# A change to a kernel

A Trainium2 kernel in Tile. Each change is traced through the code before it is run; then its result is given, and at the end why.

## The inputs

From the reference program:

~~~python
D_MODEL = 2048
BATCH = 1
SEQ = 256
DEPTH = 1
DEC_BATCH = 8
DEC_SEQ = 8
PAST_LEN = 2048
PAGE_SIZE = 128
D_A = D_MODEL
D_B = D_MODEL
CONV_A_WIDTH = 3
CONV_B_WIDTH = 31
D_FF = ((8 * D_MODEL // 3 + 255) // 256) * 256
RMS_EPS = 1e-6
LN_EPS = 1e-5
IN_SPLITS = [D_A, 2 * D_A, 3 * D_A, 3 * D_A + D_B, 3 * D_A + 2 * D_B, 3 * D_A + 2 * D_B + D_MODEL]
N_IN = 3 * D_A + 2 * D_B + 2 * D_MODEL
kernel_name = "hybrid_shortconv_conformerconv_decode_step"
_drawn_inputs = setup_inputs
def setup_inputs(seed: int = 0) -> dict:
    key = jax.random.key(seed)
    ks = jax.random.split(key, 20)
    f32 = jnp.float32
    nrm = lambda k, shape, scale: jax.random.normal(k, shape, f32) * scale
    return {
        "x_prompt": nrm(ks[0], (BATCH, SEQ, D_MODEL), 1.0),
        "x_sample": nrm(ks[1], (DEC_BATCH, DEC_SEQ, D_MODEL), 1.0),
        "state_conv_a": nrm(ks[2], (DEPTH, DEC_BATCH, CONV_A_WIDTH - 1, D_A), 0.5),
        "state_conv_b": nrm(ks[3], (DEPTH, DEC_BATCH, CONV_B_WIDTH - 1, D_B), 0.5),
        "norm_mix_g": 1.0 + nrm(ks[4], (DEPTH, D_MODEL), 0.02),
        "w_in": nrm(ks[5], (DEPTH, D_MODEL, N_IN), D_MODEL ** -0.5),
        "conv_a_w": nrm(ks[6], (DEPTH, CONV_A_WIDTH, D_A), CONV_A_WIDTH ** -0.5),
        "w_out_a": nrm(ks[7], (DEPTH, D_A, D_MODEL), D_A ** -0.5),
        "conv_b_w": nrm(ks[8], (DEPTH, CONV_B_WIDTH, D_B), CONV_B_WIDTH ** -0.5),
        "conv_b_bias": nrm(ks[9], (DEPTH, D_B), 0.02),
        "ln_b_g": 1.0 + nrm(ks[10], (DEPTH, D_B), 0.02),
        "ln_b_b": nrm(ks[11], (DEPTH, D_B), 0.02),
        "w_out_b": nrm(ks[12], (DEPTH, D_B, D_MODEL), D_B ** -0.5),
        "w_o": nrm(ks[13], (DEPTH, D_MODEL, D_MODEL), D_MODEL ** -0.5),
        "norm_ffn_g": 1.0 + nrm(ks[14], (DEPTH, D_MODEL), 0.02),
        "w_gate": nrm(ks[15], (DEPTH, D_MODEL, D_FF), D_MODEL ** -0.5),
        "w_up": nrm(ks[16], (DEPTH, D_MODEL, D_FF), D_MODEL ** -0.5),
        "w_down": nrm(ks[17], (DEPTH, D_FF, D_MODEL), D_FF ** -0.5),
        "final_norm_g": 1.0 + nrm(ks[18], (D_MODEL,), 0.02),
    }
def setup_inputs(seed=0):
    import zlib
    import numpy as np
    out = dict(_drawn_inputs(seed))
    spreads = {}
    factors = {'conv_b_bias': 4.284,
     'ln_b_g': 7.909,
     'ln_b_b': 8.0,
     'norm_ffn_g': 4.273,
     'final_norm_g': 2.845}
    for name, (base, spread) in spreads.items():
        noise = np.random.default_rng([zlib.crc32(name.encode()), seed]).standard_normal(out[name].shape)
        drawn = base * np.exp(spread * noise) if base else spread * noise
        out[name] = __import__('jax').numpy.asarray(drawn.astype(out[name].dtype))
    for name, factor in factors.items():
        out[name] = (out[name] * factor).astype(out[name].dtype)
    return out
~~~

## The kernel

This version passes the check below.

~~~python
from contextlib import ExitStack
import concourse.bass as bass
import concourse.tile as tile
from concourse import mybir
from concourse.masks import make_identity
from concourse._compat import with_exitstack
F32 = mybir.dt.float32
F32R = mybir.dt.float32r
I32 = mybir.dt.int32
AF = mybir.ActivationFunctionType
ALU = mybir.AluOpType
PSUM = bass.MemoryType.PSUM
P = 128
D = 2048
NC = D // P
T = 320
TP = 256
SB, SS = 8, 8
TS = SB * SS
WA, WB = 3, 31
DFF = 5632
NF = DFF // P
RMS_EPS = 1e-6
LN_EPS = 1e-5
KP = 4
NB = 256
RAW_BUFS = 5
SPL_BUFS = 3
SLOTS = 100
DMA_AHEAD = 4
SPL_AHEAD = 2
@with_exitstack
def trunk_kernel(ctx: ExitStack, tc: tile.TileContext, a):
    nc = tc.nc
    ve, ac, te = nc.vector, nc.scalar, nc.tensor
    const = ctx.enter_context(tc.tile_pool(name="const", bufs=1))
    io = ctx.enter_context(tc.tile_pool(name="io", bufs=3))
    wp = ctx.enter_context(tc.tile_pool(name="wp", bufs=SPL_BUFS))
    cp = ctx.enter_context(tc.tile_pool(name="cp", bufs=SLOTS))
    sm = ctx.enter_context(tc.tile_pool(name="sm", bufs=1))
    ps_acc = ctx.enter_context(tc.tile_pool(name="ps_acc", bufs=6, space=PSUM))
    ps_t = ctx.enter_context(tc.tile_pool(name="ps_t", bufs=2, space=PSUM))
    uid = [0]
    def nm(s):
        uid[0] += 1
        return f"{s}_{uid[0]}"
    def slot(s, dt=F32, shape=(P, T)):
        return cp.tile(list(shape), dt, tag="c", name=nm(s))
    def iot(s, rows=P):
        return io.tile([rows, D], F32, tag="io", name=nm(s))
    def pst(s, shape=(P, 512)):
        return ps_t.tile(list(shape), F32, tag="t", name=nm(s))
    xv = [a["x_prompt"][0, 0:P], a["x_prompt"][0, P:TP], a["x_sample"].rearrange("b t d -> (b t) d")]
    blk = [(0, P), (P, P), (2 * P, TS)]
    HD = D // 2
    xt = [iot("xt") for _ in range(3)]
    def load_x(half):
        hs = slice(half * HD, (half + 1) * HD)
        for i in range(3):
            nc.sync.dma_start(out=xt[i][: blk[i][1], hs], in_=xv[i][:, hs])
    grow = const.tile([NC, P], F32, name="grow")
    nc.scalar.dma_start(out=grow, in_=a["norm_mix_g"].rearrange("o (c p) -> (o c) p", p=P))
    load_x(0)
    ident = const.tile([P, P], F32, name="ident")
    make_identity(nc, ident)
    ones = const.tile([P, P], F32, name="ones")
    nc.gpsimd.memset(ones, 1.0)
    warm = const.tile([P, 1], F32, name="warm")
    ac.activation(out=warm, in_=ones[:, 0:1], func=AF.Sigmoid)
    gmix = const.tile([P, NC], F32, name="gmix")
    pp = pst("pp")
    te.transpose(out=pp[:, 0:NC], in_=grow, identity=ident[:NC, :NC])
    ve.tensor_copy(out=gmix, in_=pp[:, 0:NC])
    prow = const.tile([P, 5, P], F32, name="prow")
    prm = const.tile([P, 5 * P], F32, name="prm")
    def load_params():
        r0 = 16
        for n, rows in (("norm_ffn_g", 16), ("conv_b_bias", 16), ("ln_b_g", 16), ("ln_b_b", 16)):
            nc.sync.dma_start(out=prow[r0 : r0 + rows, 0, :], in_=a[n].rearrange("o (c p) -> (o c) p", p=P))
            r0 += rows
        nc.sync.dma_start(out=prow[0:16, 0, :], in_=a["final_norm_g"].rearrange("(c p) -> c p", p=P))
        nc.sync.dma_start(out=prow[80:128, 0, :], in_=a["conv_a_w"].rearrange("o j (c p) -> (o j c) p", p=P))
        cbv = a["conv_b_w"].rearrange("o j (c p) -> (o j c) p", p=P)
        nc.sync.dma_start(out=prow[:, 1:4, :], in_=cbv[0:384].rearrange("(t q) p -> q t p", q=P))
        nc.sync.dma_start(out=prow[0:112, 4, :], in_=cbv[384:496])
        pp = pst("pp")
        for t in range(4):
            te.transpose(out=pp[:, t * P : (t + 1) * P], in_=prow[:, t, :], identity=ident)
        ve.tensor_copy(out=prm[:, 0:512], in_=pp)
        pp = pst("pp")
        te.transpose(out=pp[:, 0:112], in_=prow[0:112, 4, :], identity=ident[:112, :112])
        ve.tensor_copy(out=prm[:, 512:624], in_=pp[:, 0:112])
    def col(i):
        return prm[:, i : i + 1]
    g_mix = lambda c: gmix[:, c : c + 1]
    g_fin = lambda c: col(c)
    g_ffn = lambda c: col(16 + c)
    b_cb = lambda c: col(32 + c)
    g_ln = lambda c: col(48 + c)
    b_ln = lambda c: col(64 + c)
    w_ca = lambda j, c: col(80 + j * 16 + c)
    w_cb = lambda j, c: col(128 + j * 16 + c)
    pieces = []
    units = []
    def unit(w, n0, k0, nk, acts, post):
        u = {"post": post, "acts": acts, "nk": nk, "pieces": []}
        for k in range(0, nk, KP):
            q = {"w": w, "n0": n0, "k0": k0 + k, "ka": k, "n": min(KP, nk - k)}
            u["pieces"].append(len(pieces))
            pieces.append(q)
        units.append(u)
    nload = [0]
    nsplit = [0]
    def load_to(i):
        while nload[0] <= min(i, len(pieces) - 1):
            q = pieces[nload[0]]
            n = q["n"]
            r = wp.tile([P, KP, NB], F32, tag="raw", bufs=RAW_BUFS, name=nm("raw"))
            nc.sync.dma_start(
                out=r[:, :n, :],
                in_=q["w"][q["k0"] * P : (q["k0"] + n) * P, q["n0"] : q["n0"] + NB].rearrange("(k p) n -> p k n", p=P),
            )
            q["raw"] = r
            nload[0] += 1
    def split_to(i):
        while nsplit[0] <= min(i, len(pieces) - 1):
            q = pieces[nsplit[0]]
            load_to(nsplit[0])
            n = q["n"]
            h = wp.tile([P, KP, NB], F32R, tag="whi", name=nm("whi"))
            l = wp.tile([P, KP, NB], F32R, tag="wlo", name=nm("wlo"))
            ac.copy(out=h[:, :n, :], in_=q["raw"][:, :n, :])
            ve.tensor_tensor(out=l[:, :n, :], in0=q["raw"][:, :n, :], in1=h[:, :n, :].bitcast(F32), op=ALU.subtract)
            q["hi"], q["lo"] = h, l
            nsplit[0] += 1
    bg = []
    def pump(us):
        while bg and us > 0:
            c, f = bg.pop(0)
            f()
            us -= c
    def drain():
        pump(1e9)
    def run(u, budget, pre=None, ahead=SPL_AHEAD, outer=False):
        acc = [ps_acc.tile([P, 512], F32, tag="acc", name=nm("acc")) for _ in range(2)]
        hi, lo = u["acts"]()
        nk = u["nk"]
        def prod(q, k, j):
            kk = q["ka"] + k
            wh = q["hi"][:, k, j * P : (j + 1) * P]
            wl = q["lo"][:, k, j * P : (j + 1) * P]
            o = acc[j][:, :T]
            te.matmul(o, wh, hi[kk], start=(kk == 0), stop=False)
            te.matmul(o, wh, lo[kk], start=False, stop=False)
            te.matmul(o, wl, hi[kk], start=False, stop=(kk == nk - 1))
        for n, pi in enumerate(u["pieces"]):
            load_to(pi + DMA_AHEAD)
            if pre:
                pre(n)
            split_to(pi + ahead)
            q = pieces[pi]
            if not outer:
                for k in range(q["n"]):
                    for j in range(2):
                        prod(q, k, j)
            pump(budget)
        if outer:
            for j in range(2):
                for pi in u["pieces"]:
                    for k in range(pieces[pi]["n"]):
                        prod(pieces[pi], k, j)
                u["post"](acc, j)
        else:
            u["post"](acc)
    def hilo(val, s):
        h = slot(s + "h", F32R)
        l = slot(s + "l", F32R)
        ac.copy(out=h, in_=val)
        ve.tensor_tensor(out=l, in0=val, in1=h.bitcast(F32), op=ALU.subtract)
        return h, l
    def rsqrt(v, y, t, shape):
        s = tuple(slice(0, x) for x in shape)
        vv, yy, tt = v[s], y[s], t[s]
        ve.tensor_scalar(out=tt.bitcast(I32), in0=vv.bitcast(I32), scalar1=1, scalar2=None, op0=ALU.logical_shift_right)
        ve.tensor_scalar(
            out=yy.bitcast(I32), in0=tt.bitcast(I32), scalar1=-1.0, scalar2=float(0x5F3759DF), op0=ALU.mult, op1=ALU.add
        )
        for _ in range(3):
            ve.tensor_tensor(out=tt, in0=yy, in1=vv, op=ALU.mult)
            ve.scalar_tensor_tensor(out=tt, in0=tt, scalar=-0.5, in1=yy, op0=ALU.mult, op1=ALU.mult)
            ve.scalar_tensor_tensor(out=yy, in0=tt, scalar=1.5, in1=yy, op0=ALU.add, op1=ALU.mult)
    def csum(dst, src, c):
        if c == 0:
            ve.tensor_copy(out=dst, in_=src)
        else:
            ve.tensor_tensor(out=dst, in0=dst, in1=src, op=ALU.add)
    xs = tc.dram_tile([NC, P, T], F32, name="x_scratch")
    ss = sm.tile([P, 3], F32, name="ss")
    ss2 = sm.tile([P, 3], F32, name="ss2")
    rst = sm.tile([P, 3], F32, name="rst")
    rtmp = sm.tile([P, 3], F32, name="rtmp")
    rb = sm.tile([P, T], F32, name="rb")
    ve.memset(ss, 1.0)
    ve.memset(ss2, 1.0)
    xc = [None] * NC
    r_hi, r_lo = [None] * NC, [None] * NC
    h_hi, h_lo = [None] * NC, [None] * NC
    def x_chunk(c):
        px = ps_acc.tile([P, 512], F32, tag="acc", name=nm("px"))
        for i, (t0, n) in enumerate(blk):
            te.transpose(out=px[:, t0 : t0 + n], in_=xt[i][:n, c * P : (c + 1) * P], identity=ident[:n, :n])
        r_hi[c] = slot("rh", F32R)
        r_lo[c] = slot("rl", F32R)
        ac.activation(out=r_hi[c], in_=px[:, :T], func=AF.Copy, scale=g_mix(c))
        ve.scalar_tensor_tensor(
            out=r_lo[c], in0=px[:, :T], scalar=g_mix(c), in1=r_hi[c].bitcast(F32), op0=ALU.mult, op1=ALU.subtract
        )
        xc[c] = slot("xc")
        if c % 2:
            ve.tensor_copy(out=xc[c], in_=px[:, :T])
        else:
            ac.copy(out=xc[c], in_=px[:, :T])
    def x_stat():
        for i, (_, n) in enumerate(blk):
            j1 = wp.tile([P, HD], F32, tag="raw", bufs=RAW_BUFS, name=nm("junk"))
            j2 = wp.tile([P, HD], F32, tag="raw", bufs=RAW_BUFS, name=nm("junk"))
            ac.activation(out=j1[:n, :], in_=xt[i][:n, 0:HD], func=AF.Square, accum_out=ss[:n, i : i + 1])
            ve.scalar_tensor_tensor(
                out=j2[:n, :], in0=xt[i][:n, HD:D], scalar=1.0, in1=xt[i][:n, HD:D],
                op0=ALU.mult, op1=ALU.mult, accum_out=ss2[:n, i : i + 1],
            )
        ve.tensor_tensor(out=ss, in0=ss, in1=ss2, op=ALU.add)
        ve.tensor_scalar(out=ss, in0=ss, scalar1=1.0 / D, scalar2=RMS_EPS, op0=ALU.mult, op1=ALU.add)
        rsqrt(ss, rst, rtmp, (P, 3))
        rps = pst("rps")
        for i, (t0, n) in enumerate(blk):
            dg = slot("dg", shape=(P, P))
            ve.tensor_scalar(out=dg[:n, :n], in0=ident[:n, :n], scalar1=rst[:n, i : i + 1], scalar2=None, op0=ALU.mult)
            te.matmul(rps[:, t0 : t0 + n], ones[:n, :], dg[:n, :n], start=(i == 0), stop=(i == 2), skip_group_check=True)
        ve.tensor_copy(out=rb, in_=rps[:, :T])
    def x_norm(c):
        nc.sync.dma_start(out=xs[c], in_=xc[c])
        hr = slot("hr")
        ve.scalar_tensor_tensor(out=hr, in0=xc[c], scalar=g_mix(c), in1=rb, op0=ALU.mult, op1=ALU.mult)
        h_hi[c], h_lo[c] = hilo(hr, "h")
    acts_r = lambda: (r_hi, r_lo)
    acts_h = lambda: (h_hi, h_lo)
    lnacc = sm.tile([P, T], F32, name="lnacc")
    stb = []
    def load_states():
        sbv = a["state_conv_b"].rearrange("o b j d -> (o b j) d")
        for i in range(2):
            t = iot("stb", 120)
            nc.sync.dma_start(out=t, in_=sbv[i * 120 : (i + 1) * 120])
            stb.append(t)
    def states_through():
        nc.sync.dma_start(out=a["new_b_s"][0, :, 0 : WB - 1 - SS, :], in_=a["state_conv_b"][0, :, SS : WB - 1, :])
    w_in = a["w_in"][0]
    O_B, O_C, O_V, O_GA, O_GB, O_SA, O_SB = (i * D for i in range(7))
    cb = [None] * NC
    sg = {}
    ex = [None] * NC
    def conv_b_tasks(c, up, ext):
        tasks = []
        def first():
            cb[c] = slot("cb")
            ac.activation(out=cb[c], in_=up, func=AF.Identity, scale=w_cb(WB - 1, c), bias=b_cb(c))
        def tap(j):
            s = WB - 1 - j
            o = cb[c][:, s:TP]
            ve.scalar_tensor_tensor(out=o, in0=up[:, 0 : TP - s], scalar=w_cb(j, c), in1=o, op0=ALU.mult, op1=ALU.add)
            o = cb[c][:, TP:T].rearrange("p (b t) -> p b t", b=SB)
            ve.scalar_tensor_tensor(out=o, in0=ext[:, :, j : j + SS], scalar=w_cb(j, c), in1=o, op0=ALU.mult, op1=ALU.add)
        tasks.append((0.1, first))
        for j in range(WB - 2, -1, -1):
            tasks.append((0.45, lambda j=j: tap(j)))
        tasks.append((0.4, lambda: csum(lnacc, cb[c], c)))
        return tasks
    def post_gb(b, raw):
        def f(acc):
            if b == 0:
                x_stat()
                load_states()
                load_params()
            for j in range(2):
                s = slot("sg")
                if raw:
                    ve.tensor_tensor(out=s, in0=acc[j][:, :T], in1=rb, op=ALU.mult)
                    ac.activation(out=s, in_=s, func=AF.Sigmoid)
                else:
                    ac.activation(out=s, in_=acc[j][:, :T], func=AF.Sigmoid)
                sg[2 * b + j] = s
                c = 2 * b + j
                pt = pst("sT")
                for i in range(2):
                    te.transpose(out=pt[:, i * 120 : (i + 1) * 120], in_=stb[i][:, c * P : (c + 1) * P], identity=ident[:120, :120])
                ex[c] = slot("ext", shape=(P, SB, WB - 1 + SS))
                ac.copy(out=ex[c][:, :, 0 : WB - 1], in_=pt[:, 0:240].rearrange("p (b j) -> p b j", b=SB))
        return f
    def post_ga(b, raw):
        def f(acc):
            uo = slot("uo", shape=(WB - 1 + TS, NB))
            for j in range(2):
                c = 2 * b + j
                up = slot("up")
                ext = ex[c]
                ve.tensor_tensor(out=up, in0=acc[j][:, :T], in1=sg.pop(c), op=ALU.mult)
                if raw:
                    ve.tensor_tensor(out=up, in0=up, in1=rb, op=ALU.mult)
                ac.copy(out=ext[:, :, WB - 1 :], in_=up[:, TP:T].rearrange("p (b t) -> p b t", b=SB))
                pt = pst("uT")
                te.transpose(out=pt[: WB - 1 + TS, 0:P], in_=up[:, TP - (WB - 1) : T], identity=ident)
                ac.copy(out=uo[:, j * P : (j + 1) * P], in_=pt[: WB - 1 + TS, 0:P])
                bg.extend(conv_b_tasks(c, up, ext))
            cs = slice(b * NB, (b + 1) * NB)
            nc.sync.dma_start(out=a["new_b_p"][0, 0, :, cs], in_=uo[: WB - 1])
            nc.sync.dma_start(out=a["new_b_s"][0, :, WB - 1 - SS : WB - 1, cs], in_=uo[WB - 1 :])
        return f
    csb = {}
    cva = {}
    sta = []
    a_hi, a_lo = [None] * NC, [None] * NC
    def post_c(b):
        def f(acc):
            if not sta:
                t = iot("sta", 16)
                nc.scalar.dma_start(out=t, in_=a["state_conv_a"].rearrange("o b j d -> (o b j) d"))
                sta.append(t)
            for j in range(2):
                s = slot("cs")
                ac.copy(out=s, in_=acc[j][:, :T])
                csb[2 * b + j] = s
        return f
    def post_v(b):
        def f(acc):
            vo = slot("vo", shape=(18, NB))
            for j in range(2):
                c = 2 * b + j
                cvp = slot("cvp")
                cve = slot("cve", shape=(P, SB, WA - 1 + SS))
                pt = pst("aT")
                te.transpose(out=pt[:, 0:16], in_=sta[0][:16, c * P : (c + 1) * P], identity=ident[:16, :16])
                ac.copy(out=cve[:, :, 0 : WA - 1], in_=pt[:, 0:16].rearrange("p (b j) -> p b j", b=SB))
                ve.tensor_tensor(out=cvp, in0=acc[j][:, :T], in1=csb.pop(c), op=ALU.mult)
                ac.copy(out=cve[:, :, WA - 1 :], in_=cvp[:, TP:T].rearrange("p (b t) -> p b t", b=SB))
                cvl = slot("cvl", shape=(P, 18))
                ac.copy(
                    out=cvl.rearrange("p (i t) -> p i t", t=2),
                    in_=cvp[:, TP - SS : T].rearrange("p (i t) -> p i t", t=SS)[:, :, SS - 2 :],
                )
                pt = pst("vT")
                te.transpose(out=pt[:18, 0:P], in_=cvl, identity=ident)
                ac.copy(out=vo[:, j * P : (j + 1) * P], in_=pt[:18, 0:P])
                o = slot("ca")
                os_ = o[:, TP:T].rearrange("p (b t) -> p b t", b=SB)
                ac.activation(out=o, in_=cvp, func=AF.Copy, scale=w_ca(2, c))
                for t in (1, 0):
                    s_ = WA - 1 - t
                    oo = o[:, s_:TP]
                    ve.scalar_tensor_tensor(out=oo, in0=cvp[:, 0 : TP - s_], scalar=w_ca(t, c), in1=oo, op0=ALU.mult, op1=ALU.add)
                    ve.scalar_tensor_tensor(out=os_, in0=cve[:, :, t : t + SS], scalar=w_ca(t, c), in1=os_, op0=ALU.mult, op1=ALU.add)
                cva[c] = o
            cs = slice(b * NB, (b + 1) * NB)
            nc.sync.dma_start(out=a["new_a_p"][0, 0, :, cs], in_=vo[:2])
            nc.sync.dma_start(out=a["new_a_s"][0, :, :, cs], in_=vo[2:])
        return f
    def post_b(b):
        def f(acc):
            for j in range(2):
                c = 2 * b + j
                v = slot("av")
                ve.tensor_tensor(out=v, in0=acc[j][:, :T], in1=cva.pop(c), op=ALU.mult)
                a_hi[c], a_lo[c] = hilo(v, "a")
        return f
    mu = rb
    lnv = sm.tile([P, T], F32, name="lnv")
    lnr = sm.tile([P, T], F32, name="lnr")
    lnt = sm.tile([P, T], F32, name="lnt")
    z_hi, z_lo = [None] * NC, [None] * NC
    def ln_tasks():
        tasks = []
        def mean():
            p = pst("mu")
            te.matmul(p[:, :T], ones, lnacc, start=True, stop=True)
            ve.tensor_scalar(out=mu, in0=p[:, :T], scalar1=1.0 / D, scalar2=None, op0=ALU.mult)
        tasks.append((0.5, mean))
        def center(c):
            ve.tensor_tensor(out=cb[c], in0=cb[c], in1=mu, op=ALU.subtract)
            q = slot("sq")
            ac.activation(out=q, in_=cb[c], func=AF.Square)
            csum(lnacc, q, c)
        for c in range(NC):
            tasks.append((0.8, lambda c=c: center(c)))
        def var():
            p = pst("var")
            te.matmul(p[:, :T], ones, lnacc, start=True, stop=True)
            ve.tensor_scalar(out=lnv, in0=p[:, :T], scalar1=1.0 / D, scalar2=LN_EPS, op0=ALU.mult, op1=ALU.add)
            rsqrt(lnv, lnr, lnt, (P, T))
        tasks.append((5.0, var))
        def norm(c):
            z = cb[c]
            ve.tensor_tensor(out=z, in0=z, in1=lnr, op=ALU.mult)
            s = slot("sz")
            ac.activation(out=s, in_=z, func=AF.Sigmoid, scale=g_ln(c), bias=b_ln(c))
            ve.tensor_scalar(out=z, in0=z, scalar1=g_ln(c), scalar2=b_ln(c), op0=ALU.mult, op1=ALU.add)
            ve.tensor_tensor(out=z, in0=z, in1=s, op=ALU.mult)
        for c in range(NC):
            tasks.append((1.1, lambda c=c: norm(c)))
        return tasks
    def zsplit(c):
        z_hi[c], z_lo[c] = hilo(cb[c], "z")
    gts = {}
    m_a = [None] * NC
    m_hi, m_lo = [None] * NC, [None] * NC
    def post_gate(b):
        def f(acc):
            for j in range(2):
                s = slot("gt")
                ac.activation(out=s, in_=acc[j][:, :T], func=AF.Sigmoid)
                gts[2 * b + j] = s
        return f
    def post_ya(b):
        def f(acc):
            for j in range(2):
                c = 2 * b + j
                m_a[c] = slot("ma")
                ve.tensor_tensor(out=m_a[c], in0=acc[j][:, :T], in1=gts.pop(c), op=ALU.mult)
        return f
    def post_yb(b):
        def f(acc):
            for j in range(2):
                c = 2 * b + j
                t = slot("mt")
                ve.tensor_tensor(out=t, in0=acc[j][:, :T], in1=gts.pop(c), op=ALU.mult)
                ve.tensor_tensor(out=t, in0=t, in1=m_a[c], op=ALU.add)
                m_hi[c], m_lo[c] = hilo(t, "m")
        return f
    x2 = [None] * NC
    g_hi, g_lo = [None] * NC, [None] * NC
    facc, rf = lnacc, lnr
    def post_o(b):
        def f(acc):
            for j in range(2):
                c = 2 * b + j
                xr = slot("xr")
                nc.sync.dma_start(out=xr, in_=xs[c])
                x2[c] = slot("x2")
                ve.tensor_tensor(out=x2[c], in0=acc[j][:, :T], in1=xr, op=ALU.add)
                h = slot("gh", F32R)
                l = slot("gl", F32R)
                ac.activation(out=h, in_=x2[c], func=AF.Copy, scale=g_ffn(c))
                ve.scalar_tensor_tensor(out=l, in0=x2[c], scalar=g_ffn(c), in1=h.bitcast(F32), op0=ALU.mult, op1=ALU.subtract)
                g_hi[c], g_lo[c] = h, l
                q = slot("sq")
                ac.activation(out=q, in_=x2[c], func=AF.Square)
                csum(facc, q, c)
        return f
    def ffn_stat():
        p = pst("fv")
        te.matmul(p[:, :T], ones, facc, start=True, stop=True)
        ve.tensor_scalar(out=lnv, in0=p[:, :T], scalar1=1.0 / D, scalar2=RMS_EPS, op0=ALU.mult, op1=ALU.add)
        rsqrt(lnv, rf, lnt, (P, T))
    f_hi, f_lo = [None] * NF, [None] * NF
    fp = {}
    def post_g(f0):
        def f(acc):
            for j in range(2):
                t = slot("ft")
                s = slot("fs")
                ve.tensor_tensor(out=t, in0=acc[j][:, :T], in1=rf, op=ALU.mult)
                ac.activation(out=s, in_=t, func=AF.Sigmoid)
                ve.tensor_tensor(out=t, in0=t, in1=s, op=ALU.mult)
                ve.tensor_tensor(out=t, in0=t, in1=rf, op=ALU.mult)
                fp[f0 + j] = t
        return f
    def post_u(f0):
        def f(acc):
            for j in range(2):
                t = fp.pop(f0 + j)
                ve.tensor_tensor(out=t, in0=acc[j][:, :T], in1=t, op=ALU.mult)
                f_hi[f0 + j], f_lo[f0 + j] = hilo(t, "f")
        return f
    def post_d1(b):
        def f(acc):
            for j in range(2):
                c = 2 * b + j
                ve.tensor_tensor(out=x2[c], in0=acc[j][:, :T], in1=x2[c], op=ALU.add)
        return f
    yt = []
    pv = []
    outs = [a["y_prompt"][0, 0:P], a["y_prompt"][0, P:TP], a["y_sample"].rearrange("b t d -> (b t) d")]
    def tok_sum(src, first, last):
        for i, (t0, n) in enumerate(blk):
            te.matmul(pv[0][:n, i : i + 1], src[:, t0 : t0 + n], ones[:, 0:1], start=(first and i == 0), stop=last, skip_group_check=True)
    def last_chunk(acc, c):
        x3 = x2[c]
        ve.tensor_tensor(out=x3, in0=acc[:, :T], in1=x3, op=ALU.add)
        xg = slot("xg")
        q = slot("sq")
        ac.activation(out=q, in_=x3, func=AF.Square)
        ve.tensor_scalar(out=xg, in0=x3, scalar1=g_fin(c), scalar2=None, op0=ALU.mult)
        return xg, q
    def post_d2(b):
        def f(acc, only=None):
            if not yt:
                yt.extend(iot("yt") for _ in range(3))
            for j in range(2) if only is None else (only,):
                c = 2 * b + j
                xg, q = last_chunk(acc[j], c)
                fin = c == NC - 1
                if fin:
                    pv.append(pst("pv"))
                    tok_sum(facc, True, False)
                    tok_sum(q, False, True)
                else:
                    csum(facc, q, c)
                pa = ps_acc.tile([P, 512], F32, tag="acc", name=nm("ya"))
                for i, (t0, n) in enumerate(blk):
                    te.transpose(out=pa[:n, i * P : (i + 1) * P], in_=xg[:, t0 : t0 + n], identity=ident)
                if fin:
                    finish(pa)
                else:
                    cs = slice(c * P, (c + 1) * P)
                    ac.copy(out=yt[0][:, cs], in_=pa[:, 0:P])
                    ac.copy(out=yt[1][:, cs], in_=pa[:, P : 2 * P])
                    ac.copy(out=yt[2][:TS, cs], in_=pa[:TS, 2 * P : 3 * P])
        return f
    def finish(pa):
        p = pv[0]
        ve.tensor_scalar(out=ss[:, 0:2], in0=p[:, 0:2], scalar1=1.0 / D, scalar2=RMS_EPS, op0=ALU.mult, op1=ALU.add)
        ve.tensor_scalar(out=ss[:TS, 2:3], in0=p[:TS, 2:3], scalar1=1.0 / D, scalar2=RMS_EPS, op0=ALU.mult, op1=ALU.add)
        rsqrt(ss, rst, rtmp, (P, 3))
        for i, (_, n) in enumerate(blk):
            r = rst[:n, i : i + 1]
            for h in range(2):
                lo_, hi_ = h * HD, h * HD + HD - h * P
                md = lo_ + 640
                ve.tensor_scalar(out=yt[i][:n, lo_:md], in0=yt[i][:n, lo_:md], scalar1=r, scalar2=None, op0=ALU.mult)
                ac.activation(out=yt[i][:n, md:hi_], in_=yt[i][:n, md:hi_], func=AF.Copy, scale=r)
                if h:
                    ve.tensor_scalar(out=yt[i][:n, hi_:D], in0=pa[:n, i * P : (i + 1) * P], scalar1=r, scalar2=None, op0=ALU.mult)
                nc.sync.dma_start(out=outs[i][:, h * HD : (h + 1) * HD], in_=yt[i][:n, h * HD : (h + 1) * HD])
    wg, wu, wd = a["w_gate"][0], a["w_up"][0], a["w_down"][0]
    seq = []
    def add(w, n0, k0, nk, acts, post, budget, **kw):
        unit(w, n0, k0, nk, acts, post)
        seq.append((len(units) - 1, budget, kw))
    def mark(f):
        seq.append((f, 0, None))
    def pre_x(n):
        for c in range(4 * n, 4 * n + 4):
            x_chunk(c)
    def pre_h(base):
        def f(n):
            c = base + 2 * n
            if 0 <= c < NC:
                x_norm(c)
                x_norm(c + 1)
        return f
    BG1, BG2, BG3 = 1.15, 1.15, 1.5
    for b in range(NC // 2):
        raw = b < 2
        acts = acts_r if raw else acts_h
        kg = {"pre": pre_x, "ahead": 1} if b == 0 else {"pre": pre_h(8)} if b == 1 else {}
        ka = {"pre": pre_h(0)} if b == 0 else {}
        add(w_in, O_GB + b * NB, 0, NC, acts, post_gb(b, raw), BG1, **kg)
        add(w_in, O_GA + b * NB, 0, NC, acts, post_ga(b, raw), BG1, **ka)
    mark(states_through)
    for b in range(NC // 2):
        add(w_in, O_C + b * NB, 0, NC, acts_h, post_c(b), BG2)
        add(w_in, O_V + b * NB, 0, NC, acts_h, post_v(b), BG2)
        add(w_in, O_B + b * NB, 0, NC, acts_h, post_b(b), BG2)
    mark(lambda: bg.extend(ln_tasks()))
    for b in range(NC // 2):
        add(w_in, O_SA + b * NB, 0, NC, acts_h, post_gate(b), BG3)
        add(a["w_out_a"][0], b * NB, 0, NC, lambda: (a_hi, a_lo), post_ya(b), BG3)
    mark(drain)
    mark(lambda: bg.extend((0.4, lambda c=c: zsplit(c)) for c in range(NC)))
    for b in range(NC // 2):
        add(w_in, O_SB + b * NB, 0, NC, acts_h, post_gate(b), BG3)
    mark(drain)
    for b in range(NC // 2):
        add(a["w_out_b"][0], b * NB, 0, NC, lambda: (z_hi, z_lo), post_yb(b), 0)
    for b in range(NC // 2):
        add(a["w_o"][0], b * NB, 0, NC, lambda: (m_hi, m_lo), post_o(b), 0)
    mark(ffn_stat)
    HF = NF // 2
    for half in range(2):
        for b in range(HF // 2):
            f0 = half * HF + 2 * b
            add(wg, f0 * P, 0, NC, lambda: (g_hi, g_lo), post_g(f0), 0)
            add(wu, f0 * P, 0, NC, lambda: (g_hi, g_lo), post_u(f0), 0)
        acts = lambda half=half: (f_hi[half * HF : (half + 1) * HF], f_lo[half * HF : (half + 1) * HF])
        for b in range(NC // 2):
            add(wd, b * NB, half * HF, HF, acts, (post_d2 if half else post_d1)(b), 0)
    load_to(0)
    load_x(1)
    load_to(2)
    split_to(0)
    for what, budget, kw in seq:
        if callable(what):
            what()
        else:
            run(units[what], budget, **kw)
_INS = [
    "x_prompt", "x_sample", "state_conv_a", "state_conv_b", "norm_mix_g", "w_in", "conv_a_w", "w_out_a",
    "conv_b_w", "conv_b_bias", "ln_b_g", "ln_b_b", "w_out_b", "w_o", "norm_ffn_g", "w_gate", "w_up", "w_down",
    "final_norm_g",
]
_OUTS = [
    ("y_prompt", (1, TP, D)),
    ("y_sample", (SB, SS, D)),
    ("new_a_p", (1, 1, WA - 1, D)),
    ("new_b_p", (1, 1, WB - 1, D)),
    ("new_a_s", (1, SB, WA - 1, D)),
    ("new_b_s", (1, SB, WB - 1, D)),
]
def kernel(**inputs):
    import numpy as _np
    import concourse.bacc as _bacc
    import concourse.tile as _tile
    from concourse import mybir as _mybir
    from concourse.bass_utils import run_bass_kernel_spmd as _run
    nc = _bacc.Bacc("TRN2", target_bir_lowering=False, num_devices=1)
    arrays, args = {}, {}
    for name in _INS:
        x = _np.ascontiguousarray(inputs[name])
        arrays[f"in_{name}"] = x
        args[name] = nc.dram_tensor(f"in_{name}", x.shape, _mybir.dt.from_np(x.dtype), kind="ExternalInput").ap()
    for name, shape in _OUTS:
        args[name] = nc.dram_tensor(f"out_{name}", shape, F32, kind="ExternalOutput").ap()
    with _tile.TileContext(nc) as tc:
        trunk_kernel(tc, args)
    r = _run(nc, [arrays], core_ids=[0])
    return tuple(r.results[0][f"out_{name}"] for name, _ in _OUTS)
~~~

## The check

Each version is built for the chip and then run in the instruction-level simulator with its race detector on. The run must end, and the outputs must be finite and agree with the reference within bounds. A version can fail by a data race, a semaphore race, a deadlock, NaN or inf, wrong values, a read of memory that it has not written, or a refusal by the build. The simulator fills memory that was never written with NaN and refuses most reads of bytes that still belong to an earlier tile. Tile gives a tile its slot at its first write; tiles of one tag take their slots in the order in which the code first writes them, while other ready work may be reordered; a deadlock over slots is found when the kernel is built.

## Change 1, to the kernel above

~~~diff
--- before.py
+++ after.py
@@ -102,10 +102,10 @@
     w_cb = lambda j, c: col(128 + j * 16 + c)
     pieces = []
     units = []
-    def unit(w, n0, k0, nk, acts, post):
-        u = {"post": post, "acts": acts, "nk": nk, "pieces": []}
+    def unit(w, n0, k0, nk, acts, post, nj=2):
+        u = {"post": post, "acts": acts, "nk": nk, "nj": nj, "pieces": []}
         for k in range(0, nk, KP):
-            q = {"w": w, "n0": n0, "k0": k0 + k, "ka": k, "n": min(KP, nk - k)}
+            q = {"w": w, "n0": n0, "k0": k0 + k, "ka": k, "n": min(KP, nk - k), "nb": nj * P}
             u["pieces"].append(len(pieces))
             pieces.append(q)
         units.append(u)
@@ -114,11 +114,11 @@
     def load_to(i):
         while nload[0] <= min(i, len(pieces) - 1):
             q = pieces[nload[0]]
-            n = q["n"]
+            n, nb = q["n"], q["nb"]
             r = wp.tile([P, KP, NB], F32, tag="raw", bufs=RAW_BUFS, name=nm("raw"))
             nc.sync.dma_start(
-                out=r[:, :n, :],
-                in_=q["w"][q["k0"] * P : (q["k0"] + n) * P, q["n0"] : q["n0"] + NB].rearrange("(k p) n -> p k n", p=P),
+                out=r[:, :n, :nb],
+                in_=q["w"][q["k0"] * P : (q["k0"] + n) * P, q["n0"] : q["n0"] + nb].rearrange("(k p) n -> p k n", p=P),
             )
             q["raw"] = r
             nload[0] += 1
@@ -126,13 +126,18 @@
         while nsplit[0] <= min(i, len(pieces) - 1):
             q = pieces[nsplit[0]]
             load_to(nsplit[0])
-            n = q["n"]
+            n, nb = q["n"], q["nb"]
             h = wp.tile([P, KP, NB], F32R, tag="whi", name=nm("whi"))
             l = wp.tile([P, KP, NB], F32R, tag="wlo", name=nm("wlo"))
-            ac.copy(out=h[:, :n, :], in_=q["raw"][:, :n, :])
-            ve.tensor_tensor(out=l[:, :n, :], in0=q["raw"][:, :n, :], in1=h[:, :n, :].bitcast(F32), op=ALU.subtract)
+            ac.copy(out=h[:, :n, :nb], in_=q["raw"][:, :n, :nb])
+            ve.tensor_tensor(out=l[:, :n, :nb], in0=q["raw"][:, :n, :nb], in1=h[:, :n, :nb].bitcast(F32), op=ALU.subtract)
             q["hi"], q["lo"] = h, l
             nsplit[0] += 1
+    late = []
+    def flush_late():
+        for f in late:
+            f()
+        late.clear()
     bg = []
     def pump(us):
         while bg and us > 0:
@@ -141,8 +146,8 @@
             us -= c
     def drain():
         pump(1e9)
-    def run(u, budget, pre=None, ahead=SPL_AHEAD, outer=False):
-        acc = [ps_acc.tile([P, 512], F32, tag="acc", name=nm("acc")) for _ in range(2)]
+    def run(u, budget, pre=None, ahead=SPL_AHEAD):
+        acc = [ps_acc.tile([P, 512], F32, tag="acc", name=nm("acc")) for _ in range(u["nj"])]
         hi, lo = u["acts"]()
         nk = u["nk"]
         def prod(q, k, j):
@@ -159,19 +164,13 @@
                 pre(n)
             split_to(pi + ahead)
             q = pieces[pi]
-            if not outer:
-                for k in range(q["n"]):
-                    for j in range(2):
-                        prod(q, k, j)
+            for k in range(q["n"]):
+                for j in range(u["nj"]):
+                    prod(q, k, j)
+            if n == 0:
+                flush_late()
             pump(budget)
-        if outer:
-            for j in range(2):
-                for pi in u["pieces"]:
-                    for k in range(pieces[pi]["n"]):
-                        prod(pieces[pi], k, j)
-                u["post"](acc, j)
-        else:
-            u["post"](acc)
+        u["post"](acc)
     def hilo(val, s):
         h = slot(s + "h", F32R)
         l = slot(s + "l", F32R)
@@ -500,12 +499,12 @@
         ac.activation(out=q, in_=x3, func=AF.Square)
         ve.tensor_scalar(out=xg, in0=x3, scalar1=g_fin(c), scalar2=None, op0=ALU.mult)
         return xg, q
-    def post_d2(b):
-        def f(acc, only=None):
+    def post_d2(c0, n):
+        def f(acc):
             if not yt:
                 yt.extend(iot("yt") for _ in range(3))
-            for j in range(2) if only is None else (only,):
-                c = 2 * b + j
+            for j in range(n):
+                c = c0 + j
                 xg, q = last_chunk(acc[j], c)
                 fin = c == NC - 1
                 if fin:
@@ -514,17 +513,22 @@
                     tok_sum(q, False, True)
                 else:
                     csum(facc, q, c)
-                pa = ps_acc.tile([P, 512], F32, tag="acc", name=nm("ya"))
-                for i, (t0, n) in enumerate(blk):
-                    te.transpose(out=pa[:n, i * P : (i + 1) * P], in_=xg[:, t0 : t0 + n], identity=ident)
                 if fin:
-                    finish(pa)
+                    finish(to_rows(xg))
                 else:
-                    cs = slice(c * P, (c + 1) * P)
-                    ac.copy(out=yt[0][:, cs], in_=pa[:, 0:P])
-                    ac.copy(out=yt[1][:, cs], in_=pa[:, P : 2 * P])
-                    ac.copy(out=yt[2][:TS, cs], in_=pa[:TS, 2 * P : 3 * P])
-        return f
+                    late.append(lambda c=c, xg=xg: rows_out(c, xg))
+        return f
+    def to_rows(xg):
+        pa = pst("ya")
+        for i, (t0, n) in enumerate(blk):
+            te.transpose(out=pa[:n, i * P : (i + 1) * P], in_=xg[:, t0 : t0 + n], identity=ident)
+        return pa
+    def rows_out(c, xg):
+        pa = to_rows(xg)
+        cs = slice(c * P, (c + 1) * P)
+        ac.copy(out=yt[0][:, cs], in_=pa[:, 0:P])
+        ac.copy(out=yt[1][:, cs], in_=pa[:, P : 2 * P])
+        ac.copy(out=yt[2][:TS, cs], in_=pa[:TS, 2 * P : 3 * P])
     def finish(pa):
         p = pv[0]
         ve.tensor_scalar(out=ss[:, 0:2], in0=p[:, 0:2], scalar1=1.0 / D, scalar2=RMS_EPS, op0=ALU.mult, op1=ALU.add)
@@ -542,8 +546,8 @@
                 nc.sync.dma_start(out=outs[i][:, h * HD : (h + 1) * HD], in_=yt[i][:n, h * HD : (h + 1) * HD])
     wg, wu, wd = a["w_gate"][0], a["w_up"][0], a["w_down"][0]
     seq = []
-    def add(w, n0, k0, nk, acts, post, budget, **kw):
-        unit(w, n0, k0, nk, acts, post)
+    def add(w, n0, k0, nk, acts, post, budget, nj=2, **kw):
+        unit(w, n0, k0, nk, acts, post, nj)
         seq.append((len(units) - 1, budget, kw))
     def mark(f):
         seq.append((f, 0, None))
@@ -591,8 +595,14 @@
             add(wg, f0 * P, 0, NC, lambda: (g_hi, g_lo), post_g(f0), 0)
             add(wu, f0 * P, 0, NC, lambda: (g_hi, g_lo), post_u(f0), 0)
         acts = lambda half=half: (f_hi[half * HF : (half + 1) * HF], f_lo[half * HF : (half + 1) * HF])
-        for b in range(NC // 2):
-            add(wd, b * NB, half * HF, HF, acts, (post_d2 if half else post_d1)(b), 0)
+        if half == 0:
+            for b in range(NC // 2):
+                add(wd, b * NB, 0, HF, acts, post_d1(b), 0)
+        else:
+            for b in range(NC // 2 - 1):
+                add(wd, b * NB, HF, HF, acts, post_d2(2 * b, 2), 0)
+            for c in (NC - 2, NC - 1):
+                add(wd, c * P, HF, HF, acts, post_d2(c, 1), 0, nj=1)
     load_to(0)
     load_x(1)
     load_to(2)
@@ -629,7 +639,7 @@
         args[name] = nc.dram_tensor(f"in_{name}", x.shape, _mybir.dt.from_np(x.dtype), kind="ExternalInput").ap()
     for name, shape in _OUTS:
         args[name] = nc.dram_tensor(f"out_{name}", shape, F32, kind="ExternalOutput").ap()
-    with _tile.TileContext(nc) as tc:
+    with _tile.TileContext(nc, schedule_with_timeline_sim=True) as tc:
         trunk_kernel(tc, args)
     r = _run(nc, [arrays], core_ids=[0])
     return tuple(r.results[0][f"out_{name}"] for name, _ in _OUTS)
~~~

### Trace

1. The hunks in order.
- `unit`: adds `nj` (default 2) and the piece width `nb = nj * P`.
- `load_to`: the DMA fills `r[:, :n, :nb]`, tag "raw", tile shape unchanged.
- `split_to`: `h` and `l` ("whi", "wlo") are written on `[:, :n, :nb]`; adds `late` and `flush_late`.
- `run`, head: `nj` tiles of tag "acc"; `outer` dropped.
- `run`, loop: `j` runs over `nj`; `flush_late()` after piece 0.
- `post_d2(c0, n)`: transposes move to `to_rows`, whose `pa` is `pst("ya")` (tag "t", 2 slots) instead of tag "acc"; copies into `yt` are deferred through `late`.
- `add`: passes `nj`.
- Sequence: the second half of `wd` becomes seven units of two chunks and two of one chunk.
- `TileContext` gains `schedule_with_timeline_sim=True`.

2. Does a narrow piece leave bytes that are read unwritten? For `nj=1`, `nb` = 128. The DMA writes `r[:, :n, :128]`, and both split instructions read and write only `:nb`. `prod` reads `q["hi"][:, k, j * P : (j + 1) * P]` with `j` = 0 only, so columns 0:128, and `k < q["n"]`. With `nk` = HF = 22 the pieces have n = 4, 4, 4, 4, 4, 2; the last writes k = 0, 1 and reads k = 0, 1. Reads stay inside the writes.

3. Indices of `wd`, shape (5632, 2048). Rows: `k0` = 22 + k; the last piece covers rows 42·128 = 5376 to 44·128 = 5632. Columns: b = 0 gives 0:256 (c = 0, 1), b = 3 gives 768:1024 (c = 6, 7), b = 6 gives 1536:1792 (c = 12, 13), c = 14 gives 1792:1920, c = 15 gives 1920:2048. All sixteen chunks are covered once, and `acc[0]` of each narrow unit pairs with `x2[c0]`.

4. Are the new strided operands legal? The Trainium skill, page "SBUF — State Buffer", states that partitions come from dim 0 alone and later dims step along the partition. `h[:, :n, :128]` has dim 0 over 128 partitions, a step of 256 elements and a unit step, ending at element 3·256 + 128 = 896 of a 1024-element row. The DMA runs are 512 bytes, 128 × 4 descriptors per piece at most. Dtypes and engines are as before.

5. Does the name `n` clash in `post_d2`? `for j in range(n)` reads the parameter of the enclosing function. The loop `for i, (t0, n) in enumerate(blk)` that bound `n` inside `f` is removed by the diff and now sits in `to_rows`; `tok_sum` and `finish` bind their own. `f` assigns no `n`, so the closure value holds. The lambda binds `c=c, xg=xg` at append time.

6. Is every deferred copy flushed before `finish` reads `yt`? The post of unit b = 0 appends c = 0, 1; unit b = 1 flushes them after its piece 0. The post of b = 3 appends 6, 7, flushed in b = 4. The post of b = 6 appends 12, 13, flushed in unit c = 14. Its post appends 14, flushed in unit c = 15 at n == 0. The post of c = 15 takes `fin` and appends nothing. `yt` thus holds columns 0:1920 before `finish`. There h = 0 reads 0:640 and 640:1024; h = 1 has `hi_` = 1024 + 1024 − 128 = 1920, reads 1024:1664 and 1664:1920, and writes 1920:2048 from `pa`. `yt[2]` is written and read on rows `:TS` only. Nothing unwritten is read.

7. Can tag "t" with 2 slots deadlock? Each flush of two chunks takes two `pa` tiles; each is released by its three `ac.copy` reads, which depend only on its transposes and on `yt`. The transposes need `xg`, written in the previous post, earlier in program order. In the last post: `pv` is first written by `tok_sum(facc, True, False)` and needs the slot of `pa` for c = 13, the final `pa` needs that of c = 14; both are released by copies traced earlier. `pv` and the final `pa` are then live together, two tiles in two slots, and no later "t" tile exists. No cycle forms.

8. Do `yt` slots come free? Tag "io" has 3 slots. The first write of `yt` moves from the post of b = 0 to the flush in b = 1, order 0, 1, 2. The earlier holders `stb` and `sta` have their last readers in `post_gb` and `post_v`, far upstream. The slots are free by then.

9. Do the transposes, now issued inside an open accumulation group, disturb it? The Trainium skill, page "PSUM — Partial Sum Buffer", states that `first_mm` clears written-bits over the 2 KiB bank holding the output and only that bank, and warns that two groups open at once in the same bank and quadrant cannot both use `first_mm`. `acc` and `pa` are each [128, 512] fp32, 2048 bytes, one full bank, from different pools: 6 + 2 = 8 banks. The transposes touch a "t" bank while the open groups sit in "acc" banks. For `pv`, the first matmul has `start=(first and i == 0)` over 128 partitions, clearing whatever bits the earlier transposes left in that bank; columns 1 and 2 overwrite, and the `q` pass adds. The transposes of the final `pa` go to the other live tile, hence the other bank.

10. Readers of `pa` on two engines? In `rows_out` only ScalarE reads it; in `finish` only VectorE does. Write-then-read and slot-reuse waits are generated by Tile from the tile accesses. The removed block carried no hand-written waits, and the `outer` branch had no caller setting it.

11. Does holding `xg` longer exhaust the 100 slots of tag "c"? During these units the live tiles are `x2` (16), the second-half `f_hi`/`f_lo` (44), and at most two `xg` and two `q` per post. Even counting the 32 `g_hi`/`g_lo` tiles, already released, the total is 96. Tag "acc" loses the `ya` tiles, so its pressure drops. No SBUF tile grows.

12. Is the sum of squares complete? `csum(facc, q, c)` stays in the post for c = 0..14, copying at c = 0, and `tok_sum(q, False, True)` adds c = 15. The sum matches the earlier arithmetic.

13. The implementation of `schedule_with_timeline_sim` is not among the printed lines, and the Trainium skill does not say; the verdict does not rest on it.

14. No fault was found. The riskiest new access is the final `pa` sharing the two-slot tag "t" with the live `pv`, closed by `bufs=2` on `ps_t` with both earlier `pa` tiles released in `rows_out`; next is the read of `yt` columns 1792:1920, closed by `if n == 0: flush_late()` in the unit for c = 15. The residual risk is the unseen scheduling option. The version is expected to pass.

Verdict before the run: it passes the check (chance of passing: 85 in 100).

### Result

The version passed the check.

## Why change 1 passed

A near version read memory that it had not written, or went out of bounds:

~~~text
RuntimeError: Attempt to read data for sbuf tensor yt_2747_19933 (id: 2415) accessed memory that's potentially conflicting with
  - xt_1_76 (line 50, id: 6)
  - stb_99_446 (line 50, id: 100)
~~~

From that version to this one (the hunks that bear on the fault; 5 others are left out):

~~~diff
--- before.py
+++ after.py
@@ -165,20 +165,11 @@
             split_to(pi + ahead)
             q = pieces[pi]
-            if not outer:
-                for k in range(q["n"]):
-                    for j in range(2):
-                        prod(q, k, j)
+            for k in range(q["n"]):
+                for j in range(u["nj"]):
+                    prod(q, k, j)
             if n == 0:
                 flush_late()
             pump(budget)
-        if outer:
-            flush_late()
-            for j in range(2):
-                for pi in u["pieces"]:
-                    for k in range(pieces[pi]["n"]):
-                        prod(pieces[pi], k, j)
-                u["post"](acc, j)
-        else:
-            u["post"](acc)
+        u["post"](acc)
     def hilo(val, s):
         h = slot(s + "h", F32R)
@@ -509,10 +500,10 @@
         ve.tensor_scalar(out=xg, in0=x3, scalar1=g_fin(c), scalar2=None, op0=ALU.mult)
         return xg, q
-    def post_d2(b):
-        def f(acc, only=None):
+    def post_d2(c0, n):
+        def f(acc):
             if not yt:
                 yt.extend(iot("yt") for _ in range(3))
-            for j in range(2) if only is None else (only,):
-                c = 2 * b + j
+            for j in range(n):
+                c = c0 + j
                 xg, q = last_chunk(acc[j], c)
                 fin = c == NC - 1
@@ -605,6 +596,12 @@
             add(wu, f0 * P, 0, NC, lambda: (g_hi, g_lo), post_u(f0), 0)
         acts = lambda half=half: (f_hi[half * HF : (half + 1) * HF], f_lo[half * HF : (half + 1) * HF])
-        for b in range(NC // 2):
-            add(wd, b * NB, half * HF, HF, acts, (post_d2 if half else post_d1)(b), 0, outer=half == 1 and b == NC // 2 - 1)
+        if half == 0:
+            for b in range(NC // 2):
+                add(wd, b * NB, 0, HF, acts, post_d1(b), 0)
+        else:
+            for b in range(NC // 2 - 1):
+                add(wd, b * NB, HF, HF, acts, post_d2(2 * b, 2), 0)
+            for c in (NC - 2, NC - 1):
+                add(wd, c * P, HF, HF, acts, post_d2(c, 1), 0, nj=1)
     load_to(0)
     load_x(1)
~~~

The weak point is the deferral of the copies into `yt`: `late.append(lambda c=c, xg=xg: rows_out(c, xg))` writes chunk c's columns only at the next `flush_late()`, while `finish` reads `yt` columns 0:1920. Each appended chunk needs a flush traced before `finish`.

The line that secures this is `for c in (NC - 2, NC - 1): add(wd, c * P, HF, HF, acts, post_d2(c, 1), 0, nj=1)`. Chunk 14 gets its own unit, its post appends 14, and `if n == 0: flush_late()` in the unit for chunk 15 writes columns 1792:1920 before that unit's post calls `finish`.

The near version kept chunks 14 and 15 in one unit with `outer=half == 1 and b == NC // 2 - 1`. Both of its flushes ran before the `j` loop. `u["post"](acc, j)` at j = 0 appended chunk 14, and j = 1 went to `finish` with no flush between. The ScalarE read `yt[i][:n, md:hi_]` at h = 1, columns 1664:1920, is the first access in `finish` to cover the unwritten 1792:1920; the message names the tile, not the instruction. It fits: a `yt` tile of tag "io" still holding bytes of `xt` and `stb`, earlier holders of that slot.

The ordering comes from the code; the refusal comes from the check's rule on bytes of an earlier tile. The near version on a chip: not run.

The trace in hindsight. Step 6 decided it: it followed each append to its flush, found chunk 14 flushed "in unit c = 15 at n == 0", and its count of columns 0:1920 holds. Step 14 ranked the two-slot tag "t" above the `yt` read, though the near version's fault lies in the `yt` read, which the step named second with the right closing line. Step 13 touched a left-out implementation and did not rest on it; the result settles that `schedule_with_timeline_sim=True` builds and runs in the simulator, and that tags "t", "c" and "io" give no slot deadlock.

To carry over. When writes into an output tile are deferred to a list that a later unit flushes, follow the last appended item by hand and confirm that a flush is traced between its append and the final read of those columns.
